# A change to a kernel

A Trainium2 kernel in raw Bass. Each change is traced through the code before it is run; then its result is given, and at the end why.

## The inputs

From the reference program:

~~~python
D_MODEL = 1024
BATCH = 1
SEQ = 1024
DEPTH = 1
DEC_BATCH = 8
DEC_SEQ = 1
PAST_LEN = 4096
PAGE_SIZE = 128
N_META = 16
SSD_HEADS = 8
SSD_HEAD_DIM = 64
SSD_WIDTH = SSD_HEADS * SSD_HEAD_DIM
SSD_GROUPS = 2
D_STATE = 64
CONV_W = 4
CONV_DIM = SSD_WIDTH + 2 * SSD_GROUPS * D_STATE
SSD_CHUNK = 128
MLA_HEADS = 8
QK_NOPE = 64
QK_ROPE = 32
QK_DIM = QK_NOPE + QK_ROPE
V_DIM = 64
MLA_WIDTH = MLA_HEADS * V_DIM
Q_LORA = 384
KV_LORA = 256
ROPE_THETA = 10000.0
Q_BLOCK = 128
ATTN_SCALE = QK_DIM ** -0.5
D_FF = -(-8 * D_MODEL // (3 * 256)) * 256
EPS = 1e-6
IN_COLS = SSD_WIDTH + CONV_DIM + SSD_HEADS + Q_LORA + KV_LORA + QK_ROPE
IN_SPLITS = (SSD_WIDTH, SSD_WIDTH + CONV_DIM, SSD_WIDTH + CONV_DIM + SSD_HEADS,
             SSD_WIDTH + CONV_DIM + SSD_HEADS + Q_LORA, IN_COLS - QK_ROPE)
kernel_name = 'hybrid_ssd_mla_meta_decoder_step'
~~~

The reference program's inputs, by name, type and shape:

~~~text
x_prompt: float32 [1, 1024, 1024]
x_sample: float32 [8, 1, 1024]
cache_kv_latent: float32 [1, 320, 128, 256]
cache_k_rope: float32 [1, 320, 128, 32]
state_conv: float32 [1, 8, 3, 768]
state_ssm: float32 [1, 8, 8, 64, 64]
page_table: int32 [8, 32]
meta_tokens: float32 [16, 1024]
attn_norm_g: float32 [1, 1024]
w_in: float32 [1, 1024, 1960]
conv_w: float32 [1, 4, 768]
conv_b: float32 [1, 768]
dt_bias: float32 [1, 8]
a_log: float32 [1, 8]
d_skip: float32 [1, 8]
ssd_norm_g: float32 [1, 512]
q_norm_g: float32 [1, 384]
w_uq: float32 [1, 384, 768]
kv_norm_g: float32 [1, 256]
w_ukv: float32 [1, 256, 1024]
q_head_g_nope: float32 [1, 64]
q_head_g_rope: float32 [1, 16]
k_head_g_nope: float32 [1, 64]
k_head_g_rope: float32 [1, 16]
mla_out_g: float32 [1, 512]
w_out: float32 [1, 1024, 1024]
ffn_norm_g: float32 [1, 1024]
w_gate: float32 [1, 1024, 2816]
w_up: float32 [1, 1024, 2816]
w_down: float32 [1, 2816, 1024]
~~~

## The kernel

This version passes the check below. Parts that the changes do not touch are left out, as marked.

~~~python
import math
from contextlib import ExitStack
import concourse.bass as bass
from concourse import mybir
F32 = mybir.dt.float32
F32R = mybir.dt.float32r
I32 = mybir.dt.int32
ALU = mybir.AluOpType
ACT = mybir.ActivationFunctionType
AXX = mybir.AxisListType.X
RMAX = bass.bass_isa.ReduceOp.max
ds = bass.ds
P = 128
D = 1024
KD = D // P
META = 16
SEQ = 1024
T = META + SEQ
NS = 8
TOK = T + NS
NT = SEQ // P
ODD = META + NS
SH, SP_, SN, SG = 8, 64, 64, 2
SW = SH * SP_
CONV = SW + 2 * SG * SN
CT = CONV // P
H, NOPE, ROPE, VD = 8, 64, 32, 64
HALF = ROPE // 2
QK = NOPE + ROPE
# ... lines 30 to 33 left out
N_DQ, N_KV = SH + QL, KL + ROPE
# ... lines 35 to 39 left out
KM = (SW + H * VD) // P
# ... lines 41 to 47 left out
        self.sem, self.name, self.base, self.n, self.loop = sem, name, 0, 0, None
# ... lines 49 to 64 left out
def bc(ap, n, axis):
    shape = list(ap.shape)
    shape.insert(axis, n)
    return ap.unsqueeze(axis).to_broadcast(shape)
def by_head(ap, width):
    return ap.rearrange("p (h d) -> p h d", d=width)
def tiles_block(nc, a, s, regions, loads):
    ctx = ExitStack()
    sb = lambda name, shape, dt=F32: ctx.enter_context(nc.sbuf_tensor("t_" + name, shape, dt))
    sems = []
    def sem(name):
        sems.append(nc.alloc_semaphore("t_" + name))
        return sems[-1]
    N_A, N_B, BEFORE = N_DQ + N_KV, SW + CONV, 5
    KQ, KV = QL // P, KL // P
    ps = ctx.enter_context(nc.psum_tensor("t_ps", [P, 8, 512], F32))
# ... lines 81 to 87 left out
    view = kept.views()
    ys, stout, xbcn = view("t_ys", [P, SW]), view("t_stout", [P, 2, P]), view("t_xbcn", [P, CONV])
    view = kept.views()
    rp, cq, junk_cl = view("t_rp", [P, 4, H, HALF]), view("t_cq", [P, QL]), view("t_junk_cl", [P, QL + KL])
    view = first.views()
    w1_hi, w1_lo = view("t_w1_hi", [P, KD, N_A], F32R), view("t_w1_lo", [P, KD, N_A], F32R)
    w1_raw = first.views(KD * N_A)("t_w1_raw", [P, KD, N_A])
    view = ups.views()
    uq_hi, ukv_hi = view("t_uq_hi", [P, KQ, H * QK], F32R), view("t_ukv_hi", [P, KV, H * (NOPE + VD)], F32R)
    uq_lo, ukv_lo = view("t_uq_lo", [P, KQ, H * QK], F32R), view("t_ukv_lo", [P, KV, H * (NOPE + VD)], F32R)
    view = ups.views(KQ * H * QK + KV * H * (NOPE + VD))
    uq_raw, ukv_raw = view("t_uq_raw", [P, KQ, H * QK]), view("t_ukv_raw", [P, KV, H * (NOPE + VD)])
    view = first.views()
    w2_hi1 = view("t_w2_hi1", [P, KD - BEFORE, N_B], F32R)
    raw = [view(f"t_raw{i}", [P, CT, 3 + P]) for i in range(2)]
    z = [view(f"t_z{i}", [P, SW]) for i in range(2)]
    zex, conv, ex = view("t_zex", [P, SW]), view("t_conv", [P, CT, P]), view("t_ex", [P, CT, P])
# ... lines 105 to 116 stand in the diff
    gqk, gk = sb("gqk", [QK, 1]), sb("gk", [QK, 1])
    ident, upper = sb("ident", [P, P]), sb("upper", [P, P])
# ... lines 119 to 125 stand in the diff
    xh = [sb(f"xh{i}", [P, KD, P], F32R) for i in range(2)]
    xl = [sb(f"xl{i}", [P, KD, P], F32R) for i in range(2)]
# ... lines 128 to 134 left out
    view = squares.views()
    qsq, ksq, junk = view("t_qsq", [P, H, QK]), view("t_ksq", [P, H, NOPE]), squares.views()("t_junk", [P, D])
    qT, kT = sb("qT", [QK, H, P]), sb("kT", [QK, H, P])
    V, DT, DTZ, ACS, EACS, DEC, DLAST = range(7)
    AV, U, W, LN, W1, DIN = range(6)
    LAST = NT
    weights = [sem(f"weights{i}") for i in range(KD)]
    gain_loaded, smalls, up_loaded, taps_loaded = [sem(n) for n in "gain_loaded smalls up_loaded taps_loaded".split()]
    x_loaded = [sem(f"x_loaded{i}") for i in range(2)]
# ... lines 144 to 158 stand in the diff
    stored, last_stored = loads.stored, loads.last_stored
    dve_steps, pool_steps = Steps(sem("dve_steps"), "dve"), Steps(sem("pool_steps"), "pool")
    def out(ins, name):
        ins.then_inc(S[name], 1)
    def after(eng, name, n):
        if n > 0:
            eng.wait_ge(S[name], n)
# ... lines 166 to 170 left out
    def chunk(t):
        return META if t == 0 else P
    def high_x(t):
        return xh0 if t == 0 else xh[t % 2]
    def low_x(t):
# ... lines 176 to 181 stand in the diff
    @block.sync
    def _(sp):
# ... lines 184 to 200 left out
        def store_latents(t):
            data("cl_normed", t + 1)
            for lo, hi, at, prompt in pieces(t):
                dst = a["kv_latent_prompt"][0, 0, at:at + hi - lo, :] if prompt else a["kv_latent_sample"][0, :, 0, :]
                sp.dma_start(dst, lat[lo:hi, :]).then_inc(stored["lat"], 16)
            data("kr_done", t + 1)
            for lo, hi, at, prompt in pieces(t):
                dst = a["k_rope_prompt"][0, 0, at:at + hi - lo, :] if prompt else a["k_rope_sample"][0, :, 0, :]
                sp.dma_start(dst, kr[t % 2][lo:hi, :]).then_inc(stored["kr"], 16)
        def store_x(t):
            sp.wait_ge(S["xl_done1"], t + 1)
            sp.dma_start(s["xh"][t - 1], xh[t % 2][:, :, :].bitcast(F32)).then_inc(xT_stored, 16)
            sp.dma_start(s["xl"][t - 1], xl[t % 2][:, :, :].bitcast(F32)).then_inc(xT_stored, 16)
        def load_turned(t):
            sp.dma_start(xh[t % 2][:, :, :].bitcast(F32), s["xh"][t - 1]).then_inc(xT_loaded[t % 2], 16)
            sp.dma_start(xl[t % 2][:, :, :].bitcast(F32), s["xl"][t - 1]).then_inc(xT_loaded[t % 2], 16)
        def store_heads(t):
            data("v_copied", t + 1)
            for lo, hi, at, _ in pieces(t):
                sp.dma_start(s["v"][at:at + hi - lo, :], v[lo:hi, :]).then_inc(stored["v"], 16)
# ... lines 221 to 226 left out
            for lo, hi, at, _ in pieces(t):
                sp.dma_start(s["kT"][:, :, at:at + hi - lo].rearrange("h d t -> d h t"),
                             kT[:, :, lo:hi]).then_inc(stored["kT"], 16)
            data("qT_copied1", t + 1)
# ... lines 231 to 236 stand in the diff
            sp.dma_start(w1_raw[:, kd, :], a["w_in"][0, kd * P:(kd + 1) * P, N_B:IN]).then_inc(weights[kd], 16)
        small = lambda dst, src: sp.dma_start(dst, src).then_inc(smalls, 16)
        small(dt_b[:, :], a["dt_bias"].to_broadcast([P, SH]))
# ... lines 240 to 242 left out
        for dst, name in ((gqk, "q"), (gk, "k")):
# ... lines 244 to 249 left out
        taps = lambda dst, src: sp.dma_start(dst, src).then_inc(taps_loaded, 16)
        taps(neg_a[:, :], a["a_log"].to_broadcast([P, SH]))
        taps(d_skip[:, :], a["d_skip"].to_broadcast([P, SH]))
        load_x(3)
        for t in range(NT + 1):
            store_latents(t)
            if t < LAST:
                store_x(t + 1)
            if t < KD:
                load_w2(t)
            if t == LAST:
                sp.wait_ge(S["kv_ready"], LAST + 1)
                taps(sconv[0:CW0, :], a["state_conv"][0].rearrange("b k c -> (b k) c"))
                taps(sconv[CW0:CW0 + 4, :], a["conv_w"][0])
# ... lines 264 to 267 left out
            if t == LAST - 1:
                sp.wait_ge(S["kv_ready"], LAST)
                sp.wait_ge(xT_stored, 32 * (LAST - 1))
# ... lines 271 to 277 stand in the diff
        sp.dma_start(a["conv_sample"][0, :, 0:2, :], a["state_conv"][0, :, 1:3, :]).then_inc(last_stored, 16)
        sp.dma_start(a["conv_sample"][0, :, 2, :], xbcn[META:ODD, :]).then_inc(last_stored, 16)
        sp.wait_ge(S["z_silu"], 1)
# ... lines 281 to 285 left out
        for t in range(1, NT + 1):
# ... lines 287 to 292 stand in the diff
                    sp.wait_ge(stored[n], 16 * (NT + 2))
# ... lines 294 to 298 left out
            sp.dma_start(s["ys"][at:at + n, :], ys[0:n, :]).then_inc(stored["ys"], 16)
# ... lines 300 to 302 left out
        sp.dma_start(s["ys"][META + (LAST - 1) * P:T, :], ys[:, :]).then_inc(stored["ys"], 16)
# ... lines 304 to 311 left out
    def _(pool):
# ... lines 313 to 351 left out
        def head_rstd(t):
            R = rows(t)
            pool.wait_ge(S["qk_sums"], t + 1)
            pool.wait_ge(S["kr_squared"], t + 1)
# ... lines 356 to 369 stand in the diff
            after(pool, "yo_ready", t)
            out(pool.tensor_tensor(out=cz[:, :, 0:R], in0=bc(conv[:, CT - 1, 0:R], SG, 1), in1=gmask[:, :, 0:R],
                                   op=ALU.mult), "cz_ready")
        def decayed(t):
            C = chunk(t)
            pool.wait_ge(S["seg_exp"], t + 1)
            pool.wait_ge(S["cb_taken"], t + 1)
            for g in range(SG):
                own = seg[t % 2][0:C, 4 * g:4 * g + 4, 0:C]
                ins = pool.tensor_tensor(out=own, in0=own, in1=bc(cbm[0:C, g, 0:C], 4, 1), op=ALU.mult)
            out(ins, "att_ready")
        def weighted(t):
            C = chunk(t)
            pool.wait_ge(S["xdt_ready"], t + 1)
            if t == 0:
                pool.wait_ge(S["dec_done"], 1)
# ... lines 386 to 391 left out
        def y_norm(t):
            C = chunk(t)
# ... lines 394 to 418 left out
        pool.wait_ge(S["kv_ready"], LAST + 1)
# ... lines 420 to 441 stand in the diff
    @block.scalar
    def _(act):
        act.preload_act_table_set("natural_log_exp_and_others")
        act.dma_start(attn_g[:, :], a["attn_norm_g"].rearrange("o (k p) -> p (o k)", p=P)).then_inc(gain_loaded, 16)
        def copy(dst, src, name):
            out(act.activation(dst, src, ACT.Copy), name)
# ... lines 448 to 466 left out
        def high_w2(kd):
            act.wait_ge(weights[kd], 32)
            if kd == BEFORE:
                act.wait_ge(S["kv_ready"], LAST + 1)
            out(act.activation(w2_hi(kd), w2_raw[:, kd, :], ACT.Copy, scale=attn_g[:, kd:kd + 1]), "w2_hi")
# ... lines 472 to 484 left out
        def high_latents(t):
            R = rows(t)
            for j, n in ((0, 4), (1, 1)):
                act.wait_ge(S[f"clT_ready{j}"], t + 1)
                copy(clh[:, 4 * j:4 * j + n, 0:R], turned(j, n, R), f"clh_done{j}")
        def copy_keys(t):
            R = rows(t)
            free(act, "kT", t)
            for j, b in ((0, 4), (1, 5)):
                act.wait_ge(S[f"kT_ready{j}"], t + 1)
                copy(kT[:, 4 * j:4 * j + 4, 0:R], ps[0:QK, b, 0:4 * R].rearrange("p (h r) -> p h r", r=R), f"kT_copied{j}")
# ... lines 496 to 523 left out
        def keep_raw(t):
# ... lines 525 to 530 left out
            copy(raw[t % 2][:, 4:6, 3:3 + R], ps[:, 1, 256:256 + 2 * R].rearrange("p (k r) -> p k r", r=R), "raw_copied1")
        def first_tap(t):
# ... lines 533 to 542 stand in the diff
            R = rows(t)
            act.wait_ge(S["z_ready"], t + 1)
            after(act, "y_done", t - 1)
            act.activation(z[t % 2][0:R, :], ps[0:R, 2, :], ACT.Copy, scale=0.5)
            after(act, "z_silu", t)
            out(act.activation(zex[0:R, :], ps[0:R, 2, :], ACT.Tanh, scale=0.5), "z_tanh")
# ... lines 549 to 555 stand in the diff
            own = seg[t % 2][0:C, :, 0:C]
            out(act.activation(own, own, ACT.Exp), "seg_exp")
# ... lines 558 to 565 left out
        def square_y(t):
            C = chunk(t)
            act.wait_ge(S["y_done"], t + 1)
            w = SW // SG
            for g in range(SG):
                ins = act.activation(junk_y[0:C, g * w:(g + 1) * w], y[0:C, g * w:(g + 1) * w], ACT.Square,
                                     scale=w ** -0.5, accum_out=sty[0:C, g:g + 1])
# ... lines 573 to 577 left out
        for kd in range(KD):
# ... lines 579 to 587 left out
        high_latents(0)
        for n in range(KV):
            copy(ukv_hi[:, n, :], ukv_raw[:, n, :], "ukv_hi")
        for t in range(NT):
            if t > 0:
                copy_keys(t - 1)
                high_latents(t)
            if t + 2 <= LAST:
                square_x(t + 2)
            if 1 <= t < 1 + BEFORE:
                high_w2(t - 1)
            square_queries(t + 1)
            copy_queries(t)
            copy_values(t)
            square_heads(t)
            square_latents(t + 1)
            if t + 2 <= LAST:
                high_rows(t + 2)
        copy_keys(LAST - 1)
        high_w2(BEFORE)
        high_latents(LAST)
        for kd in range(BEFORE + 1, KD):
            high_w2(kd)
        act.wait_ge(taps_loaded, 16 * 2)
        out(act.activation(neg_a[:, :], neg_a[:, :], ACT.Exp), "a_exp")
        act.wait_ge(S["dt_taken"], LAST + 1)
# ... lines 614 to 622 stand in the diff
        act.wait_ge(S["sconv_ready"], 1)
        turned_taps = ps[:, 3, P:P + CT * N_TAPS].rearrange("p (c r) -> p c r", c=CT)
# ... lines 625 to 631 left out
        act.wait_ge(S["acs_ready"], 1)
        flat = lambda i, d=dts: d[:, i, :, :].rearrange("p t h -> p (t h)")
# ... lines 634 to 639 stand in the diff
        for t in range(NT + 1):
# ... lines 641 to 647 left out
            if t < LAST:
# ... lines 649 to 651 left out
                copy_z(t + 1)
                exp_seg(t + 1)
# ... lines 654 to 659 stand in the diff
            R = rows(t)
# ... lines 661 to 672 left out
        def low_w2(kd):
            dve.wait_ge(S["w2_hi"], kd + 1)
            out(dve.scalar_tensor_tensor(out=w2_lo[:, kd, :], in0=w2_raw[:, kd, :], scalar=attn_g[:, kd:kd + 1],
                                         in1=w2_hi(kd).bitcast(F32), op0=ALU.mult, op1=ALU.subtract), "w2_lo")
# ... lines 677 to 688 left out
        def low_latents(t):
            R = rows(t)
            for j, n in ((0, 4), (1, 1)):
                dve.wait_ge(S[f"clh_done{j}"], t + 1)
                out(dve.tensor_tensor(out=cll[:, 4 * j:4 * j + n, 0:R], in0=turned(j, n, R),
                                      in1=clh[:, 4 * j:4 * j + n, 0:R].bitcast(F32), op=ALU.subtract), f"cll_done{j}")
        def keep_queries(t):
            R = rows(t)
            free(dve, "qT", t)
            for j, b in ((0, 6), (1, 7)):
                dve.wait_ge(S[f"qT_ready{j}"], t + 1)
                out(dve.tensor_scalar(qT[:, 4 * j:4 * j + 4, 0:R], ps[0:QK, b, 0:4 * R].rearrange("p (h r) -> p h r", r=R),
                                      gqk[:, 0:1], None, ALU.mult), f"qT_copied{j}")
# ... lines 702 to 721 left out
        def convolve(t):
            R, C, odd = rows(t), chunk(t), t == 0
            own_raw = raw[t % 2]
            if odd:
                dve.wait_ge(S["halo_clear"], 1)
                dve.wait_ge(S["sconv_copied"], 1)
                dve.wait_ge(S["raw_copied1"], t + 1)
            else:
                dve.wait_ge(S["tap_done"], t)
            for kk in range(0 if odd else 1, 4):
                for j in range(CT):
                    parts = [(0, C, own_raw[:, j, kk:kk + C])]
                    if odd:
# ... lines 735 to 741 stand in the diff
                            ins = dve.scalar_tensor_tensor(out=o, in0=src, scalar=conv_w[:, j, kk:kk + 1], in1=o,
                                                           op0=ALU.mult, op1=ALU.add)
                if kk < 3:
                    dve_steps(dve, ins)
# ... lines 746 to 761 stand in the diff
            out(dve.scalar_tensor_tensor(out=dtt[:, W1, :, :], in0=dtt[:, W, :, :], scalar=-1.0, in1=dtt[:, U, :, :],
                                         op0=ALU.add, op1=ALU.subtract), "dt_w")
        def steps_done():
            dve.wait_ge(S["dt_ln"], 1)
            dve.wait_ge(S["dt_w"], 1)
# ... lines 767 to 770 left out
            for dst, src, R in ((dta_s[:, :], dts[0:ODD, DT, 0, :], ODD), (dts[0:META, DTZ, 0, :], dts[0:META, DT, 0, :], META)):
# ... lines 772 to 781 stand in the diff
            dve.wait_ge(S["acs_taken"], 1)
# ... lines 783 to 793 stand in the diff
            dve.wait_ge(S["yo_ready"], t + 1)
# ... lines 795 to 801 left out
            dve.wait_ge(S["z_silu"], t + 1)
            out(dve.tensor_tensor(out=y[0:C, :], in0=y[0:C, :], in1=z[t % 2][0:C, :], op=ALU.mult), "y_done")
        def norm_y(t):
            C = chunk(t)
            dve.wait_ge(S["y_rstd"], t + 1)
            if t > 0:
                dve.wait_ge(stored["ys"], t * 16)
# ... lines 809 to 825 left out
        def scaled(t):
            C = chunk(t)
# ... lines 828 to 831 left out
        def masked(t):
            C = chunk(t)
            dve.wait_ge(S["cb_ready"], t + 1)
# ... lines 835 to 840 left out
        for kd in range(KD):
# ... lines 842 to 855 left out
        for n in range(KV):
            dve.wait_ge(S["ukv_hi"], n + 1)
            out(dve.tensor_tensor(out=ukv_lo[:, n, :], in0=ukv_raw[:, n, :], in1=ukv_hi[:, n, :].bitcast(F32), op=ALU.subtract),
                "ukv_lo")
        for t in range(NT):
            if t > 0:
                keep_queries(t - 1)
                low_latents(t)
            if t + 2 <= LAST:
                norm_x(t + 2)
            if 1 <= t < 1 + BEFORE:
                low_w2(t - 1)
            take_steps(t + 1)
            head_sums(t)
            norm_heads(t)
            norm_latents(t + 1)
            if t + 2 <= LAST:
                low_rows(t + 2)
        keep_queries(LAST - 1)
        low_w2(BEFORE)
        low_latents(LAST)
        for kd in range(BEFORE + 1, KD):
            low_w2(kd)
        steps_from(0)
        steps_done()
        head_sums(LAST)
        norm_heads(LAST)
        keep_queries(LAST)
# ... lines 884 to 904 left out
    def _(pe):
        def product(dst, lhsT, rhs, name):
            for n, (l, r) in enumerate(zip(lhsT, rhs)):
                ins = pe.matmul(dst, l, r, start=(n == 0), stop=(n == len(lhsT) - 1))
            if name:
                out(ins, name)
        def split_product(dst, hi, lo, w_hi, w_lo, name, before=None):
# ... lines 912 to 919 left out
        def turn(dst, srcs, name):
            for d, src in zip(dst, srcs):
                ins = pe.transpose(d, src, ident[0:src.shape[0], 0:src.shape[0]])
            out(ins, name)
# ... lines 924 to 978 left out
        def turn_heads(t):
            R = rows(t)
            pe.wait_ge(S["k_normed"], t + 1)
            pe.wait_ge(S["q_copied"], t + 1)
            for j, b in ((0, 4), (1, 5)):
                turn([ps[0:QK, b, n * R:(n + 1) * R] for n in range(4)],
                     [k[0:R, 4 * j + n, :] for n in range(4)], f"kT_ready{j}")
            pe.wait_ge(S["q_normed"], t + 1)
            for j, b in ((0, 6), (1, 7)):
                turn([ps[0:QK, b, n * R:(n + 1) * R] for n in range(4)],
                     [q[0:R, 4 * j + n, :] for n in range(4)], f"qT_ready{j}")
# ... lines 990 to 1012 left out
        def turn_xbc(t):
# ... lines 1014 to 1017 left out
                pe.wait_ge(S["sconv_copied"], 1)
# ... lines 1019 to 1032 stand in the diff
            pe.wait_ge(S["yd_taken"], t + 1)
            product(ps[:, 4, :], [bn[0:C, 0:P]], [xw[0:C, :]], "st_ready")
        def turn_conv(t):
            R = rows(t)
            pe.wait_ge(S["conv_silu"], t + 1)
# ... lines 1038 to 1041 left out
            if t == 0:
                pe.wait_ge(S["din_done"], 1)
            turn([ps[0:R, 5, n * P:(n + 1) * P] for n in range(nb)], [conv[:, 4 + n, 0:R] for n in range(nb)], "bT_ready")
        def outer(t):
            C = chunk(t)
            pe.wait_ge(S["cz_ready"], t + 1)
            pe.wait_ge(S["bn_copied"], t + 1)
            product(ps[0:C, 5, 2 * P:2 * P + 2 * C], [conv[:, 4, 0:C]], [cz[:, :, 0:C]], "cb_ready")
        def scan_outputs(t):
            C = chunk(t)
# ... lines 1052 to 1065 left out
        hi, lo = stationary(0)
        for kd in range(KD):
            pe.wait_ge(S["w1_lo"], kd + 1)
            for bank, c0, c1, name in ((2, 0, N_DQ, "dq_ready"), (3, N_DQ, N_A, "kv_ready")):
                for l, r in ((hi, w1_hi), (hi, w1_lo), (lo, w1_hi)):
                    ins = pe.matmul(ps[0:ODD, bank, 0:c1 - c0], l[kd], r[:, kd, c0:c1],
                                    start=(kd == 0 and l is hi and r is w1_hi), stop=(kd == KD - 1 and l is lo))
                if kd == KD - 1:
                    out(ins, name)
        for t in range(NT + 1):
            if t > 0:
                turn_heads(t - 1)
            turn_latents(t)
            if t < LAST:
                project_queries(t + 1)
            else:
                project_z(0)
            up_queries(t)
            up_latents(t)
            if t < LAST:
                project_latents(t + 1)
            if t + 2 <= LAST:
# ... lines 1088 to 1094 left out
        pe.wait_ge(S["dt_done"], 1)
        pe.wait_ge(S["kT_copied1"], LAST + 1)
        n = (NT + 1) * SH
        flat = dts[:, DTZ, :, :].rearrange("p t h -> p (t h)")
# ... lines 1099 to 1107 stand in the diff
            if t >= 1:
                state_in(t - 1)
# ... lines 1110 to 1116 stand in the diff
            scan_outputs(t)
# ... lines 1118 to 1138 left out
        sb = lambda name, shape: ctx.enter_context(nc.sbuf_tensor("r_" + name, shape, F32))
        self.mix_g, self.ffn_g, self.mhalf, self.eps = sb("mix_g", [P, KM]), sb("ffn_g", [P, KD]), sb("mhalf", [P, 2]), sb("eps", [P, 2])
        self.ident = self.w_lo.views(KM * D)("ident", [P, P])
class Arena:
# ... lines 1143 to 1146 left out
    def views(self, at=0):
        def view(name, shape, dt=F32):
            nonlocal at
            begin, at = at, at + (math.prod(shape[1:]) + 7) // 8 * 8
            assert at <= self.size, (name, at, self.size)
            return self.nc.alloc_sbuf_tensor_at(name, shape, dt, offset=self.base + 4 * begin)
        return view
class QkvLoads:
    EARLY = NT + 1
    def __init__(self, nc, ctx, s, regions):
# ... lines 1157 to 1160 left out
        sem = lambda name: ctx.enter_context(nc.semaphore(name))
        self.loaded = [sem(f"a_loaded{t}") for t in range(5)]
        self.stored = {n: sem("t_stored_" + n) for n in "ys lat kr qT kT v".split()}
# ... lines 1164 to 1168 left out
    def load(self, sp, t):
# ... lines 1170 to 1172 left out
        sp.dma_start(self.k[:, :, cols], self.s["kT"][:, :, cols].rearrange("h d t -> d h t")).then_inc(done, 16)
        sp.dma_start(self.q[:, :, cols], self.s["qT"][:, :, cols].rearrange("h d t -> d h t")).then_inc(done, 16)
        sp.dma_start(self.v[0:n, self.slot(t), :], self.s["v"][cols, :]).then_inc(done, 16)
class OutWeights:
    def __init__(self, nc, ctx, regions):
        sem = lambda name: ctx.enter_context(nc.semaphore("w_" + name))
        self.raw = regions.w_lo.views()("w_raw", [P, KM, D])
        self.hi, self.lo = regions.w_hi.views()("w_hi", [P, KM, D], F32R), regions.w_lo.views()("w_lo", [P, KM, D], F32R)
        rows = regions.rows.views()
        self.ys = [rows(f"m_ys{i}", [P, SW]) for i in range(2)]
# ... lines 1183 to 1187 left out
    def load_rows(self, sp, s, i, t):
        R, row, att_row = (NS, T, SEQ) if t == 0 else (P, (t - 1) * P + META, (t - 1) * P)
        sp.dma_start(self.ys[i % 2][0:R, :], s["ys"][row:row + R, :]).then_inc(self.rows_loaded[i % 2], 16)
        sp.dma_start(self.at[i % 2][0:R, :], s["att"][att_row:att_row + R, :]).then_inc(self.rows_loaded[i % 2], 16)
    def high(self, act, k):
        act.activation(self.hi[:, k, :], self.raw[:, k, :], ACT.Copy).then_inc(self.hi_done, 1)
# ... lines 1194 to 1197 left out
    def wait_low(self, pe, k):
        own = self.lo_by_dve if k in self.lo_by_dve else self.lo_by_pool
        pe.wait_ge(self.lo_done[k in self.lo_by_dve], own.index(k) + 1)
class Pages:
    def __init__(self, nc, ctx, a, s, regions):
        sb = lambda name, shape, dt=F32: ctx.enter_context(nc.sbuf_tensor("p_" + name, shape, dt))
        sem = lambda name: ctx.enter_context(nc.semaphore("p_" + name))
# ... lines 1205 to 1233 left out
def attention_block(nc, s, pages, regions, qkv):
    ctx = ExitStack()
    sb = lambda name, shape, dt=F32: ctx.enter_context(nc.sbuf_tensor("a_" + name, shape, dt))
    sems = []
    def sem(name):
        sems.append(nc.alloc_semaphore("a_" + name))
        return sems[-1]
    HT = 4
    QT = 32
# ... lines 1243 to 1248 left out
    K = len(units)
# ... lines 1250 to 1254 left out
    for t in range(NT):
        own = [n for n in range(K) if units[n][0] == t]
# ... lines 1257 to 1261 left out
    ps = ctx.enter_context(nc.psum_tensor("a_ps", [P, 8, 512], F32))
    flat = ps[:, :, :].rearrange("p b c -> p (b c)")
# ... lines 1264 to 1280 left out
        sem(n) for n in ("consts", "scores_ready", "max_ready", "exp_done")]
# ... lines 1282 to 1285 left out
    dve_steps = Steps(sem("dve_steps"), "attention dve")
# ... lines 1287 to 1295 left out
    def places(n):
        t, heads = units[n]
        W = (t + 1) * P
        per = max(1, 512 // W)
        return [1536 * (n % 2) + (i // per) * 512 + (i % per) * W for i in range(len(heads))], W
    def blocks_of(n):
        t, heads = units[n]
# ... lines 1303 to 1479 left out
        def turn(n):
            pe.wait_ge(exp_done, n + 1)
            for g in range(2):
                if n >= 1:
                    pe.wait_ge(copied[g], first_turns(n) - 1 if g == 0 else n)
                if not is_tail(n):
                    t = units[n][0]
                    cols = [(i * (t + 1) + b) * P for i, h, b in blocks_of(n)[g]]
                else:
                    cols = [(g * 4 + b) * P for b in range(4)]
                for c, lo in enumerate(cols):
                    ins = pe.transpose(ps[:, 6 + g, c * P:(c + 1) * P], prob[n % 2][:, lo:lo + P], ident[:, :])
                ins.then_inc(turned[g], 1)
# ... lines 1493 to 1557 left out
        sem = lambda name: ctx.enter_context(nc.semaphore("s_" + name))
# ... lines 1559 to 1569 left out
        self.ones8, self.ones, self.sel = tail("s_b_ones8", [H, P]), tail("s_b_ones", [P, 1]), tail("s_b_sel", [P, H])
# ... lines 1571 to 1583 left out
        self.S = {n: sem(n) for n in names}
        self.pool_steps, self.dve_steps = Steps(sem("pool_steps"), "samples pool"), Steps(sem("dve_steps"), "samples dve")
    def out(self, ins, name):
        ins.then_inc(self.S[name], 1)
# ... lines 1588 to 1599 left out
        for dst, n in ((self.gq, "q"), (self.gk, "k")):
# ... lines 1601 to 1607 left out
        for row, src in ((self.M_, self.m_all), (self.L_, self.l_all)):
# ... lines 1609 to 1630 left out
        self.out(act.activation(pair, pair, ACT.Exp, scale=SCALE), "merge_exp")
# ... lines 1632 to 1636 left out
        S, ps, ssq, sraw, rs, steps = self.S, self.ps, self.ssq[p], self.sraw[p], self.rs, self.dve_steps
# ... lines 1638 to 1677 left out
        S, steps, row = self.S, self.dve_steps, lambda i: self.mg[:, i, :]
# ... lines 1679 to 1729 left out
    sb = lambda name, shape, dt=F32: ctx.enter_context(nc.sbuf_tensor("s_b_" + name, shape, dt))
    sem = lambda name: ctx.enter_context(nc.semaphore("s_" + name))
    HP = d.HP
    BH = NS * SH
    ps = d.ps
# ... lines 1735 to 1759 left out
    S, pool_steps, dve_steps = d.S, d.pool_steps, d.dve_steps
# ... lines 1761 to 1763 left out
    def after(eng, name, n):
        if not (isinstance(n, int) and n <= 0):
            eng.wait_ge(S[name], n)
# ... lines 1767 to 2031 left out
        def turn(b, p, g):
            gg = d.group_of(b, g)
            pe.wait_ge(lat_loaded[p][g], (b - p + 2) * (GP * 16))
            page = lambda j, lo, hi: latn[p][:, GP * g + j, lo:hi]
            for bank in range(2):
                after(pe, "l_done", 2 * gg + bank - 1)
                for c in range(2):
                    for j in range(2):
                        at = (c * 2 + j) * P
                        ins = pe.transpose(ps[:, bank, at:at + P], page(2 * bank + j, c * P, (c + 1) * P), pages.ident[:, :])
                out(ins, "t_ready")
            after(pe, "tc_copied", gg)
            out(pe.transpose(ps[:, 2, 0:P], krn[p][:, GP * g:GP * (g + 1), :].rearrange("p j d -> p (j d)"), pages.ident[:, :]), "tc_ready")
# ... lines 2045 to 2106 left out
        sem = lambda name: ctx.enter_context(nc.semaphore("u_" + name))
        self.halves = regions.arena(ctx, "halves", 4 * KM * P)
        at_first, at_second = self.halves.views(), regions.w_hi.views()
        self.raw = regions.rows.views()("gu_raw", [P, 2, KD, P])
        self.hi, self.lo = [], []
        for i, view in enumerate((at_first, at_second)):
# ... lines 2113 to 2126 left out
    sb = lambda name, shape, dt=F32: ctx.enter_context(nc.sbuf_tensor("m_" + name, shape, dt))
    sem = lambda name: ctx.enter_context(nc.semaphore("m_" + name))
    ps = d.ps
    AW = H * VD
    LAST = NT
    mix_g, ffn_g, mhalf, eps, ident = regions.mix_g, regions.ffn_g, regions.mhalf, regions.eps, regions.ident
    ys, at = weights.ys, weights.at
# ... lines 2134 to 2145 left out
    S = {x: sem(x) for x in names}
    pool_steps, dve_steps = Steps(sem("pool_steps"), "mixing pool"), Steps(sem("dve_steps"), "mixing dve")
    block = ctx.enter_context(nc.Block())
    def out(ins, name):
        ins.then_inc(S[name], 1)
    def after(eng, name, count):
        if count > 0:
            eng.wait_ge(S[name], count)
# ... lines 2154 to 2386 left out
def ffn_block(nc, a, ps, h, nT_hi, nT_lo, up, regions):
    ctx = ExitStack()
    sb = lambda name, shape, dt=F32: ctx.enter_context(nc.sbuf_tensor("f_" + name, shape, dt))
    sem = lambda name: ctx.enter_context(nc.semaphore("f_" + name))
# ... lines 2391 to 2414 left out
    S = {x: sem(x) for x in names}
    dve_steps, pool_steps = Steps(sem("dve_steps"), "ffn dve"), Steps(sem("pool_steps"), "ffn pool")
    block = ctx.enter_context(nc.Block())
    def out(ins, name):
        ins.then_inc(S[name], 1)
# ... lines 2420 to 2630 left out
        down(PARTS - 1, 0)
    ctx.close()
# ... lines 2633 to 2639 stand in the diff
    with nc.allow_non_contiguous_dma(reason="small vectors into columns"):
# ... lines 2641 to 2690 left out
~~~

## The check

Each version is built for the chip and then run in the instruction-level simulator with its race detector on. The run must end, and the outputs must be finite and agree with the reference within bounds. A version can fail by a data race, a semaphore race, a deadlock, NaN or inf, wrong values, a read of memory that it has not written, or a refusal by the build. The simulator fills memory that was never written with NaN and refuses most reads of bytes that still belong to an earlier tile. The race detector takes semaphore waits and drains, with what follows from them, as order. Queue order serves between TensorE's matmuls and transposes, except in the row-tile case below; on another engine it does not order a compute instruction's write after an earlier compute instruction's read, whatever the distance. It also counts as data races, when nothing orders them, two engines on one PSUM bank and 32-partition quadrant, reads included; two matmuls from different row tiles of one tiling mode into one bank and quadrant; and two Pool instructions in which different Q7 cores both read or both write the same 16 partitions, the cores being counted from each operand's start partition. A wait on an engine's compute instruction covers its earlier compute instructions. Most reads of SBUF or PSUM bytes last written under another tensor's name are refused, padding included.

## Change 1, to the kernel above

~~~diff
--- before.py
+++ after.py
@@ -105,12 +105,11 @@
     xs, xdt = view("t_xs", [P, SW]), view("t_xdt", [P, SW])
     sconv, dtt = view("t_sconv", [N_TAPS, CONV]), view("t_dtt", [P, 6, NT + 1, SH])
     view = ups.views()
-    ud_hi, ud_lo = view("t_ud_hi", [P, SH, P], F32R), view("t_ud_lo", [P, SH, P], F32R)
     seg = [view(f"t_seg{i}", [P, SH, P]) for i in range(2)]
     cbm, bn, cz = view("t_cbm", [P, SG, P]), view("t_bn", [P, 2 * P]), view("t_cz", [P, SG, P])
     xw, dx, y, junk_y = [view("t_" + n, [P, SW]) for n in "xw dx y junk_y".split()]
     gmask, state, sT = view("t_gmask", [P, SG, P]), view("t_state", [P, 4 * SP_]), view("t_sT", [P, CT, N_TAPS])
-    ones, ones_r = view("t_ones", [P, P]), view("t_ones_r", [P, P], F32R)
+    ones, acsT = view("t_ones", [P, P]), view("t_acsT", [(NT + 1) * SH, P])
     attn_g, qn_g = sb("attn_g", [P, KD]), sb("qn_g", [P, KQ])
     kvn_g, cs = sb("kvn_g", [P, KL]), sb("cs", [P, NT + 1, 2 * HALF])
     dt_b, neg_a, d_skip = sb("dt_b", [P, SH]), sb("neg_a", [P, SH]), sb("d_skip", [P, SH])
@@ -119,7 +118,6 @@
     mhalf, eps = sb("mhalf", [P, 2 * H]), sb("eps", [P, 2 * H])
     conv_w, conv_b = sT[:, :, CW0:CW0 + 4], sT[:, :, CW0 + 4]
     dts = sb("dts", [P, 7, NT + 1, SH])
-    dta_hi, dta_lo = sb("dta_hi", [P, (NT + 1) * SH], F32R), sb("dta_lo", [P, (NT + 1) * SH], F32R)
     dta_s = sb("dta_s", [ODD, SH])
     stx, stc, sty, stq = sb("stx", [P, 4]), sb("stc", [P, 4]), sb("sty", [P, 4]), sb("stq", [P, 5 * H])
     xh0, xl0 = sb("xh_odd", [P, KD, ODD], F32R), sb("xl_odd", [P, KD, ODD], F32R)
@@ -144,15 +142,16 @@
     sample_loaded = sem("sample_loaded")
     xT_stored, xT_loaded = sem("xT_stored"), [sem(f"xT_loaded{i}") for i in range(2)]
     odd_qk, odd_stored = sem("odd_qk"), sem("odd_stored")
+    acs_stored, acs_spread = sem("acs_stored"), [sem(f"acs_spread{i}") for i in range(2)]
     names = """consts a_exp w1_hi w1_lo w2_hi w2_lo uq_hi uq_lo ukv_hi ukv_lo gains
     x_squared x_rstd x_normed xT_ready0 xT_ready1 xh_done0 xh_done1 xl_done0 xl_done1
     dq_ready kv_ready dq_squared kv_squared kr_taken dt_taken cl_rstd cl_normed clT_ready0 clT_ready1
     clh_done0 clh_done1 cll_done0 cll_done1 q_ready kvu_ready q_copied kn_squared v_copied kr_done kr_squared
     q_roped q_squared qk_sums qk_rstd kn_taken k_normed q_normed kT_ready0 kT_ready1 qT_ready0 qT_ready1
     kT_copied0 kT_copied1 qT_copied0 qT_copied1
-    masks dt_abs dt_exp dt_w dt_ln dt_done dta_split acs_ready acs_taken din_done dec_done
+    masks dt_abs dt_exp dt_w dt_ln dt_done acs_ready acs_taken acsT_ready acsT_copied din_done dec_done
     xbc_ready xbc_copied xbcT_ready0 xbcT_ready1 sconv_ready sconv_copied raw_copied0 raw_copied1 z_ready z_tanh z_silu
-    halo_clear halo_done tap_done conv_done conv_tanh conv_silu cz_ready ud_ready bc_ready seg_done seg_exp
+    halo_clear halo_done tap_done conv_done conv_tanh conv_silu cz_ready seg_done seg_exp
     xs_ready bT_ready bn_copied xs_copied xdt_ready cb_ready cb_taken att_ready xw_ready dx_ready
     yd_ready yo_ready yo_taken yd_taken y_done y_squared y_rstd y_normed st_ready state_done stout_ready stout_copied""".split()
     S = {n: sem(n) for n in names}
@@ -176,6 +175,7 @@
         return xl0 if t == 0 else xl[t % 2]
     def w2_hi(kd):
         return w2_hi0[:, kd, :] if kd < BEFORE else w2_hi1[:, kd - BEFORE, :]
+    summed = ps[:, 6:8, :].rearrange("p b n -> p (b n)")[:, 0:CT * P].rearrange("p (c r) -> p c r", c=CT)
     def turned(bank, n, R):
         return ps[:, bank, 0:n * R].rearrange("p (k r) -> p k r", r=R)
     block = ctx.enter_context(nc.Block())
@@ -231,6 +231,11 @@
             for lo, hi, at, _ in pieces(t):
                 sp.dma_start(s["qT"][:, :, at:at + hi - lo].rearrange("h d t -> d h t"),
                              qT[:, :, lo:hi]).then_inc(stored["qT"], 16)
+        def spread_acs(t):
+            if t >= 2:
+                sp.wait_ge(S["yd_ready"], t - 1)
+            sp.dma_start(seg[t % 2][:, :, :].rearrange("p h i -> p (h i)"),
+                         s["acs"][t:t + 1, :].to_broadcast([P, SH * P])).then_inc(acs_spread[t % 2], 16)
         load_x(0)
         load_x(1)
         for kd in range(KD):
@@ -271,7 +276,11 @@
                 load_turned(1)
         sp.wait_ge(xT_stored, 32 * LAST)
         load_turned(2)
-        sp.wait_ge(S["dt_done"], 1)
+        sp.wait_ge(S["acsT_copied"], 1)
+        sp.dma_start(s["acs"].rearrange("t (h i) -> (t h) i", h=SH), acsT[:, :]).then_inc(acs_stored, 16)
+        sp.wait_ge(acs_stored, 16)
+        spread_acs(0)
+        spread_acs(1)
         sp.dma_start(s["s_dt"], dts[META:ODD, DT, 0, :]).then_inc(odd_stored, 16)
         sp.dma_start(s["s_dta"], dta_s[META:ODD, :]).then_inc(odd_stored, 16)
         sp.wait_ge(S["xbc_copied"], 1)
@@ -287,6 +296,8 @@
             if t + 2 <= LAST:
                 sp.wait_ge(S["z_ready"], t + 1)
                 load_turned(t + 2)
+            if t + 1 <= LAST:
+                spread_acs(t + 1)
             if t == LAST:
                 sp.wait_ge(S["z_ready"], LAST + 1)
                 for n in ("qT", "kT", "v"):
@@ -356,14 +367,6 @@
             pool_steps(pool, pool.tensor_tensor(out=stq[0:R, H:2 * H], in0=stq[0:R, H:2 * H],
                                                 in1=stq[0:R, 4 * H:4 * H + 1].to_broadcast([R, H]), op=ALU.add))
             out(rstd(stq[0:R, 2 * H:4 * H], stq[0:R, 0:2 * H]), "qk_rstd")
-        def spread_steps(t):
-            C = chunk(t)
-            after(pool, "bc_ready", t)
-            pool.wait_ge(S["dta_split"], 1)
-            for dst, src in ((ud_hi, dta_hi), (ud_lo, dta_lo)):
-                ins = pool.tensor_tensor(out=dst[:, :, 0:C], in0=bc(upper[:, 0:C], SH, 1),
-                                         in1=bc(src[:, t * SH:(t + 1) * SH].bitcast(F32), C, 2), op=ALU.mult)
-            out(ins, "ud_ready")
         def mask_c(t):
             R = rows(t)
             pool.wait_ge(S["conv_silu"], t + 1)
@@ -420,22 +423,17 @@
         out(pool.memset(raw[0][:, :, 0:3], 0.0), "halo_clear")
         pool.wait_ge(S["kvu_ready"], LAST + 1)
         pool.memset(ones[:, :], 1.0)
-        pool.memset(ones_r[:, :].bitcast(F32), 1.0)
         pool.memset(state[:, :], 0.0)
         pool_steps(pool, pool.memset(gmask[:, :, :], 0.0))
         pool_steps(pool, pool.memset(gmask[0:SN, 0, :], 1.0))
         out(pool.memset(gmask[SN:P, 1, :], 1.0), "masks")
         pool.wait_ge(S["masks"], 1)
-        spread_steps(0)
-        spread_steps(1)
         mask_c(0)
         for t in range(NT + 1):
             if t >= 1:
                 y_norm(t - 1)
             decayed(t)
             weighted(t)
-            if t + 2 <= LAST:
-                spread_steps(t + 2)
             if t < LAST:
                 mask_c(t + 1)
         y_norm(LAST)
@@ -533,10 +531,9 @@
             after(act, "raw_copied1", t + 1)
             copy(raw[t % 2][:, :, 0:3], raw[1 - t % 2][:, :, P:P + 3], "halo_done")
             act.wait_ge(S["halo_done"], t + 1)
-            act.wait_ge(S["cb_ready"], t)
-            act.wait_ge(S["cz_ready"], t)
+            act.wait_ge(S["conv_silu"], t)
             for j in range(CT):
-                ins = act.activation(conv[:, j, :], raw[t % 2][:, j, 0:P], ACT.Identity, scale=conv_w[:, j, 0:1],
+                ins = act.activation(summed[:, j, :], raw[t % 2][:, j, 0:P], ACT.Identity, scale=conv_w[:, j, 0:1],
                                      bias=conv_b[:, j:j + 1])
             out(ins, "tap_done")
         def copy_z(t):
@@ -549,7 +546,7 @@
         def tanh_conv(t):
             R = rows(t)
             act.wait_ge(S["conv_done"], t + 1)
-            out(act.activation(ex[:, :, 0:R], conv[:, :, 0:R], ACT.Tanh), "conv_tanh")
+            out(act.activation(ex[:, :, 0:R], summed[:, :, 0:R], ACT.Tanh), "conv_tanh")
         def exp_seg(t):
             C = chunk(t)
             act.wait_ge(S["seg_done"], t + 1)
@@ -614,9 +611,9 @@
         out(act.activation(dtt[:, AV, :, :], dts[:, V, :, :], ACT.Abs), "dt_abs")
         act.wait_ge(S["dt_abs"], 1)
         out(act.activation(dtt[:, U, :, :], dtt[:, AV, :, :], ACT.Exp, scale=-1.0), "dt_exp")
-        copy_z(0)
         act.wait_ge(S["dt_w"], 1)
         out(act.activation(dtt[:, LN, :, :], dtt[:, W, :, :], ACT.Ln), "dt_ln")
+        copy_z(0)
         copy_queries(LAST)
         copy_values(LAST)
         square_heads(LAST)
@@ -634,6 +631,8 @@
         act.activation(flat(EACS), ps[:, 5, 0:n], ACT.Exp)
         act.activation(flat(ACS), ps[:, 5, 0:n], ACT.Copy)
         out(act.activation(flat(DLAST), ps[:, 5, n:2 * n], ACT.Exp), "acs_taken")
+        act.wait_ge(S["acsT_ready"], 1)
+        copy(acsT[:, :], ps[0:n, 5, 2 * P:3 * P], "acsT_copied")
         act.wait_ge(S["din_done"], 1)
         out(act.activation(flat(DEC), flat(DIN, dtt), ACT.Exp), "dec_done")
         exp_seg(0)
@@ -654,6 +653,7 @@
         square_y(LAST)
         act.wait_ge(S["stout_ready"], 1)
         copy(stout[:, :, :], ps[:, 5, 0:2 * P].rearrange("p (b n) -> p b n", b=2), "stout_copied")
+        act.preload_act_table_set("natural_log_exp_and_others")
     @block.vector
     def _(dve):
         def norm_x(t):
@@ -735,7 +735,7 @@
                         own = own_raw[:, j, 3 + META:3 + ODD] if kk == 3 else sT[:, j, 0:CW0].rearrange("p (b k) -> p b k", k=3)[:, :, kk]
                         parts.append((META, ODD, own))
                     for lo, hi, src in parts:
-                        o = conv[:, j, lo:hi]
+                        o = summed[:, j, lo:hi]
                         if kk == 0:
                             ins = dve.tensor_scalar(o, src, conv_w[:, j, 0:1], conv_b[:, j:j + 1], ALU.mult, ALU.add)
                         else:
@@ -746,16 +746,16 @@
             out(ins, "conv_done")
             if odd:
                 out(dve.tensor_copy(raw[0][:, :, P:P + 3], raw[0][:, :, META:META + 3]), "halo_done")
-        def gate(dst, tanh):
-            return dve.scalar_tensor_tensor(out=dst, in0=tanh, scalar=1.0, in1=dst, op0=ALU.add, op1=ALU.mult)
+        def gate(dst, tanh, src):
+            return dve.scalar_tensor_tensor(out=dst, in0=tanh, scalar=1.0, in1=src, op0=ALU.add, op1=ALU.mult)
         def silu_conv(t):
             R = rows(t)
             dve.wait_ge(S["conv_tanh"], t + 1)
-            out(gate(conv[:, :, 0:R], ex[:, :, 0:R]), "conv_silu")
+            out(gate(conv[:, :, 0:R], ex[:, :, 0:R], summed[:, :, 0:R]), "conv_silu")
         def silu_z(t):
             R = rows(t)
             dve.wait_ge(S["z_tanh"], t + 1)
-            out(gate(z[t % 2][0:R, :], zex[0:R, :]), "z_silu")
+            out(gate(z[t % 2][0:R, :], zex[0:R, :], z[t % 2][0:R, :]), "z_silu")
         def steps_from(t):
             dve.wait_ge(S["dt_exp"], 1)
             dve_steps(dve, dve.tensor_scalar(dtt[:, W, :, :], dtt[:, U, :, :], 1.0, None, ALU.add))
@@ -772,10 +772,6 @@
                 dve.scalar_tensor_tensor(out=dst, in0=src, scalar=-1.0, in1=neg_a[0:R, :], op0=ALU.mult, op1=ALU.mult)
             out(dve.scalar_tensor_tensor(out=dts[:, DTZ, 1:, :], in0=dts[:, DT, 1:, :], scalar=-1.0, in1=bc(neg_a[:, :], NT, 1),
                                          op0=ALU.mult, op1=ALU.mult), "dt_done")
-            dve.wait_ge(S["dt_done"], 1)
-            flat = dts[:, DTZ, :, :].rearrange("p t h -> p (t h)")
-            dve_steps(dve, dve.tensor_copy(dta_hi[:, :], flat))
-            out(dve.tensor_tensor(out=dta_lo[:, :], in0=flat, in1=dta_hi[:, :].bitcast(F32), op=ALU.subtract), "dta_split")
         def decays():
             n = (NT + 1) * SH
             flat = lambda i, d=dts: d[:, i, :, :].rearrange("p t h -> p (t h)")
@@ -783,11 +779,10 @@
             out(dve.tensor_tensor(out=flat(DIN, dtt), in0=ps[:, 5, n:2 * n], in1=flat(ACS), op=ALU.subtract), "din_done")
         def segments(t):
             C = chunk(t)
-            dve.wait_ge(S["bc_ready"], t + 1)
-            every = ps[0:C, 6:8, 0:4 * C].rearrange("p b (h i) -> p b h i", i=C)
+            dve.wait_ge(acs_spread[t % 2], 16 * (t // 2 + 1))
             for h in range(SH):
-                ins = dve.tensor_scalar(seg[t % 2][0:C, h, 0:C], every[:, h // 4, h % 4, :], dts[0:C, ACS, t, h:h + 1], 0.0,
-                                        ALU.subtract, ALU.min)
+                own = seg[t % 2][0:C, h, 0:C]
+                ins = dve.tensor_scalar(own, own, dts[0:C, ACS, t, h:h + 1], 0.0, ALU.subtract, ALU.min)
             out(ins, "seg_done")
         def outputs(t):
             C = chunk(t)
@@ -1019,14 +1014,6 @@
             turn([ps[:, 3, n * R:(n + 1) * R] for n in range(4)], [xbcn[0:R, n * P:(n + 1) * P] for n in range(4)], "xbcT_ready0")
             turn([ps[:, 1, 256 + n * R:256 + (n + 1) * R] for n in range(2)],
                  [xbcn[0:R, n * P:(n + 1) * P] for n in range(4, CT)], "xbcT_ready1")
-        def spread(t):
-            C = chunk(t)
-            pe.wait_ge(S["ud_ready"], t + 1)
-            after(pe, "seg_done", t)
-            for b in range(2):
-                heads = slice(4 * b, 4 * b + 4)
-                product(ps[:, 6 + b, 0:4 * C], [ones_r[:, :]] * 2, [ud_hi[:, heads, 0:C], ud_lo[:, heads, 0:C]],
-                        "bc_ready" if b else None)
         def state_in(t):
             C = chunk(t)
             pe.wait_ge(S["xw_ready"], t + 1)
@@ -1099,9 +1086,8 @@
         pe.wait_ge(S["masks"], 1)
         product(ps[:, 5, 0:n], [upper[:, :]], [flat], None)
         product(ps[:, 5, n:2 * n], [ones[:, :]], [flat], "acs_ready")
-        pe.wait_ge(S["qT_copied1"], LAST + 1)
-        pe.wait_ge(S["qT_copied0"], LAST + 1)
-        spread(0)
+        pe.wait_ge(S["acs_taken"], 1)
+        turn([ps[0:n, 5, 2 * P:3 * P]], [dts[:, ACS, :, :].rearrange("p t h -> p (t h)")], "acsT_ready")
         for t in range(NT + 1):
             if t < LAST:
                 project_xbc(t + 1)
@@ -1110,7 +1096,6 @@
             turn_conv(t)
             if t < LAST:
                 turn_xbc(t + 1)
-                spread(t + 1)
             outer(t)
             if t < LAST:
                 project_z(t + 1)
@@ -2633,7 +2618,7 @@
 def program(nc, a):
     d = lambda name, shape: nc.dram_tensor(name, shape, F32, kind="Internal").ap()
     s = {
-        "ys": d("s_ys", (TOK, SW)), "v": d("s_v", (TOK, SW)), "xh": d("s_xh", (NT, P, KD, P)), "xl": d("s_xl", (NT, P, KD, P)), "qT": d("s_qT", (H, QK, TOK)), "kT": d("s_kT", (H, QK, TOK)),
+        "ys": d("s_ys", (TOK, SW)), "v": d("s_v", (TOK, SW)), "xh": d("s_xh", (NT, P, KD, P)), "xl": d("s_xl", (NT, P, KD, P)), "acs": d("s_acs", (NT + 1, SH * P)), "qT": d("s_qT", (H, QK, TOK)), "kT": d("s_kT", (H, QK, TOK)),
         "s_z": d("s_z", (NS, SW)), "s_x": d("s_x", (NS, SW)), "s_bc": d("s_bc", (NS, 2 * P)),
         "att": d("s_att", (SEQ + NS, H * VD)), "s_dt": d("s_dt", (NS, SH)), "s_dta": d("s_dta", (NS, SH)), "s_y": d("s_y", (NS, SW)), "s_q": d("s_q", (NS, H, QK)), "s_k": d("s_k", (NS, H, QK)),
     }
~~~

### Trace

1. Hunks in order.
- Views: `ud_hi`, `ud_lo`, `ones_r` go; `acsT` [72, 128] is added in `ups`; `seg` and later views move down.
- `dta_hi`, `dta_lo` go.
- New semaphores `acs_stored`, `acs_spread[0..1]`, `acsT_ready`, `acsT_copied`; `dta_split`, `ud_ready`, `bc_ready` go.
- `summed`: PSUM banks 6 and 7 flattened, columns 0:768 (CT = 6).
- SP `spread_acs(t)`: broadcast DMA of `s["acs"][t]` into `seg[t % 2]`.
- SP: wait on `dt_done` becomes `acsT_copied`; store of `acsT`; spreads 0, 1.
- SP loop: `spread_acs(t + 1)`.
- Pool: `spread_steps` and the `ones_r` memset go.
- ACT `first_tap`: waits `cb_ready`, `cz_ready` become `conv_silu`; writes `summed`.
- `tanh_conv` reads `summed`.
- `copy_z(0)` moves after the Ln.
- ACT copies bank 5 columns 256:384 to `acsT`.
- A table preload ends ACT.
- DVE `convolve` accumulates in `summed`; `gate` takes a source; `silu_conv` writes `conv`.
- DVE split of `dta` goes; `segments` works in place on `seg`.
- PE `spread` goes, with waits `qT_copied0/1`; a transpose into bank 5 is added.
- DRAM `s_acs` [9, 1024].

2. Are the new operands legal? `summed[:, j, :]` covers flat columns 128j to 128j+127, so j = 0..3 lie in bank 6 and j = 4, 5 in bank 7. The DVE tap has `out=o, in0=src, in1=o`: one tensor input from PSUM, `src` and the scalar in SBUF. `gate` has `in0=ex` in SBUF and `in1=summed`. The Trainium skill, PSUM — Partial Sum Buffer, allows VectorE at most one PSUM tensor input and 4-byte writes; both hold with fp32. The transpose takes [128, 72] and writes `ps[0:72, 5, 256:384]`, inside one bank. The store maps 72 rows of 128 onto [9, 1024]. Shapes agree.

3. Is `acsT` written before it is read? ACT writes all 72 × 128, increments `acsT_copied`; SP waits for it, stores, waits `acs_stored >= 16`, then spreads. Each spread writes the whole `seg` slot under its own name. The dropped wait on `dt_done` follows from the chain `dt_done` → PE products → `acs_taken` → `acsT_ready` → `acsT_copied`. The `ups` bytes were last read by PE in `up_latents(LAST)`; Pool waits `kvu_ready`, and PE waits `masks` before the products, so the same chain covers the reuse.

4. Counts on `acs_spread`. Spreads run for t = 0, 1, then t + 1 = 2..8. Slot 0 receives t = 0, 2, 4, 6, 8; `segments(8)` waits 16 × 5 = 80, which matches. `segments(1)` waits 16, `segments(7)` 64. `spread_acs(2)` waits `yd_ready >= 1`, the product of tile 0 that consumes `seg[0]` after `att_ready`, `seg_exp` and `seg_done`. So the next increment follows the earlier wait, and one DMA per slot is in flight. The increment of `yd_ready` stands in the left-out `scan_outputs`.

5. Can the SP loop hang? At trip t SP waits `z_ready >= t + 1`, then `yd_ready >= t`. PE trip t − 1 gives both, `project_z(t)` then `scan_outputs(t - 1)`, which needs only spread t − 1, issued earlier. The place of `segments(t + 1)` in the DVE loop is left out; ACT calls `exp_seg(t + 1)` in trip t, needing spread t + 1 and hence `yd_ready >= t`, from the trip before. No cycle shows.

6. Bank 5, PE against ACT. The transpose waits `acs_taken`, ACT's last read of columns 0:144 before the copy. ACT's copy waits `acsT_ready`. That pair is ordered.

7. Bank 5, DVE against the new accesses. `decays` runs `dve.wait_ge(S["acs_taken"], 1)` and then reads `in0=ps[:, 5, n:2 * n]`, all four quadrants, ending in `din_done`. The PE transpose is released by the same `acs_taken` and writes bank 5, partitions 0..71, quadrants 0 to 2. Does PE wait for `din_done` first? The lines between the products and `turn` are printed whole: `masks`, two products, `acs_taken`, `turn`. PE's wait on `din_done` lies later, in `turn_conv(0)`. Does DVE wait for PE? `decays` has the single wait on `acs_taken`; `acsT_ready` and `acsT_copied` are new names, and the diff gives DVE no wait on either. An earlier DVE wait cannot imply the transpose unless through a changed chain: `segments(0)` waits `acs_spread[0]`, which follows `acsT_copied`. If `segments(0)` precedes `decays()` on DVE, the read is ordered after both new accesses. The call order, lines 884 to 904, is left out. The printed hints: `segments` reads `dts[ACS]` with no wait on `acs_taken` of its own, and its old wait `bc_ready` came from `spread(0)`, which had no wait on `acs_taken`. So in the passing code `segments(0)` can only have been ordered after ACT's write of `ACS` by the wait inside `decays`. `decays()` therefore precedes `segments(0)`. The DVE read and the PE write share bank 5 with nothing between them; disjoint columns do not help, since the same page counts collisions by bank and quadrant. ACT's copy also precedes its `din_done` wait, a second unordered pair on bank 5.

8. Bank 5 afterwards. `turn_conv(0)` writes bank 5 columns 0:256 after `din_done` and `conv_silu >= 1`. `conv_silu` follows `tanh_conv(0)` on ACT; if that call stands after the `acsT` copy it covers it. Its place is left out.

9. Banks 6 and 7, first use. `keep_queries(LAST)` reads them on DVE; `convolve(0)` then writes `summed` on DVE. The removed PE waits `qT_copied0/1` guarded the old writer. `convolve(0)` waits `halo_clear`, `sconv_copied`, `raw_copied1`; none visibly follows `qT_copied1 >= 9`. Queue order does not order this write after the read, so a race is possible; lines 1014 to 1017 are left out. PE's transposes there are covered by the `qT_ready` waits.

10. Banks 6 and 7, steady state. `first_tap(t)` waits `conv_silu >= t`, DVE's last read of `summed`, which itself follows `conv_tanh`. DVE taps wait `tap_done >= t`; Tanh waits `conv_done`; `gate` waits `conv_tanh`. ACT and DVE alternate.

11. `conv` overwrite. `silu_conv(t)` now writes `conv`, read by `outer(t - 1)` and `mask_c(t - 1)`. The waits `cb_ready`, `cz_ready` left `first_tap`, and `silu_conv` gained none. `masked(t - 1)` waits `cb_ready >= t`, which follows `cz_ready`; it closes this only if it precedes `silu_conv(t)` in the left-out DVE loop.

12. Values. `seg[p, h, i]` becomes `acs[t, h, i]` minus `ACS[p, t, h]`, clipped at 0, the quantity the old `segments` formed. For t = 0 only 0:16 is used. Nothing printed changes the result.

13. Weighing. Step 7 gives two engines on bank 5 released by one semaphore with no wait between them, on every schedule the detector can see; steps 9 and 11 add possible races later. No refusal, hang or unwritten read precedes it. The forecast is a data race, a PSUM bank conflict between the new transpose and the read in `decays`.

Verdict before the run: it fails with a data race (chance of passing: 14 in 100).

### Result

The version failed with a data race.

~~~text
RaceCondition: Single-core race (core 0)
WRITE(t_ps) without proper synchronization with prior op READ(t_ps) which is DVE instruction #164, but this WRITE is only synchronized with DVE instructions through #163.
Prior Instruction I-1945 : DVE TensorScalarPtr wait:S[t_qT_ready0]>=9 out=[dt.float32@t_qT_set:[[1024, 96], [1, 512]]] in=[dt.float32@t_ps_set+3072:[[4096, 96], [1, 512]], dt.float32@t_gqk_set:[[1, 96], [1, 1]]] op0=AluOpType.mult reverse0=False op1=AluOpType.bypass reverse1=False apply_transpose=False is_tensor_scalar_addr=False is_scalar_tensor_tensor=False is_tensor_tensor_scan=False negate_second_output=False  update:S[t_qT_copied0]++1
Current Instruction I-1951 : DVE TensorScalarPtr wait:S[t_raw_copied1]>=1 out=[dt.float32@t_ps_set+3072:[[4096, 128], [1, 16]]] in=[dt.float32@t_raw0_71_set:[[786, 128], [1, 16]], dt.float32@t_sT_93_set+24:[[174, 128], [1, 1]], dt.float32@t_sT_93_set+28:[[174, 128], [29, 1]]] op0=AluOpType.mult reverse0=False op1=AluOpType.add reverse1=False apply_transpose=False is_tensor_scalar_addr=False is_scalar_tensor_tensor=False is_tensor_tensor_scan=False negate_second_output=False 
~~~

## Trying a fix

Step 9 found this: I-1945, DVE #164, reads bank 6 in `keep_queries(LAST)`; I-1951, `convolve(0)`, writes it after `raw_copied1`, covered only through #163. `convolve` needs `qT_copied1`, whose ninth count covers both reads. The patch also mends steps 7, 8 and 11.

~~~diff
--- before.py
+++ after.py
@@ -724,4 +724,5 @@
             own_raw = raw[t % 2]
             if odd:
+                dve.wait_ge(S["qT_copied1"], LAST + 1)
                 dve.wait_ge(S["halo_clear"], 1)
                 dve.wait_ge(S["sconv_copied"], 1)
@@ -752,4 +753,5 @@
             R = rows(t)
             dve.wait_ge(S["conv_tanh"], t + 1)
+            after(dve, "cb_ready", t)
             out(gate(conv[:, :, 0:R], ex[:, :, 0:R], summed[:, :, 0:R]), "conv_silu")
         def silu_z(t):
@@ -1028,5 +1030,5 @@
             nb = 2 if t == 0 else 1
             if t == 0:
-                pe.wait_ge(S["din_done"], 1)
+                pe.wait_ge(S["acsT_copied"], 1)
             turn([ps[0:R, 5, n * P:(n + 1) * P] for n in range(nb)], [conv[:, 4 + n, 0:R] for n in range(nb)], "bT_ready")
         def outer(t):
@@ -1087,5 +1089,5 @@
         product(ps[:, 5, 0:n], [upper[:, :]], [flat], None)
         product(ps[:, 5, n:2 * n], [ones[:, :]], [flat], "acs_ready")
-        pe.wait_ge(S["acs_taken"], 1)
+        pe.wait_ge(S["din_done"], 1)
         turn([ps[0:n, 5, 2 * P:3 * P]], [dts[:, ACS, :, :].rearrange("p t h -> p (t h)")], "acsT_ready")
         for t in range(NT + 1):
~~~

`qT_copied1 >= 9` covers both query copies. PE's transpose now follows `din_done`, which implies `acs_taken`, and `turn_conv(0)` follows ACT's copy. `cb_ready >= t` guards the overwrite of `conv` and implies `cz_ready`; `first_tap` used to wait on it, so no cycle is expected. The risks are that `decays()` rests on PE work placed after the transpose, or that a race in left-out lines now shows. Passing is likelier than not. Chance of passing: 80 in 100.

The patched version passed the check.

The run confirms that the reported race is gone and that nothing else fails in the check; the patched version was not run on a chip. The patch cures the fault. The hunks for steps 7, 8 and 11 were not run alone, and those for steps 8 and 11 guess at left-out lines, so the forms "mends" and "guards" are unproven for them. PE now waits for more: its transpose waits for `din_done`, and `turn_conv(0)` for ACT's copy.

## Why change 1 failed

The deciding rule is the check's: off TensorE, queue order does not order a compute instruction's write after an earlier compute instruction's read. In the passing kernel this tap wrote `conv` in SBUF, and the next writer of banks 6 and 7, `spread(0)`, stood behind PE's waits on `qT_copied1` and `qT_copied0` at `LAST + 1`; the change removed both.

Harm on a chip is unsettled: the Trainium skill, PSUM — Partial Sum Buffer, calls the VectorE queue strict FIFO and defines collisions between different engines, and its page VectorE: DVE Perf Modes warns of same-engine read-after-write, whereas this pair is a write after a read.

The trace in hindsight. The trace reached a data race mainly by another cause: step 13 ranked the bank 5 conflict of step 7 first. Step 9 named the reported pair and the removed `qT_copied0/1` waits but called it only "possible". Step 13 is false in "steps 9 and 11 add possible races later": the step 9 race was reported first, and it was certain under the check. Its forecast also names the wrong pair for the report, the transpose and the read in `decays`. The result settles that no left-out wait ordered that write. The bank 5 conflict of step 7 is likely real by the printed lines, but no run tested it alone: the first run stopped at the other pair, and the patched version orders both bank 5 pairs through `din_done`. It also adds waits for steps 8 and 11, and whether left-out lines already gave that order stays open. Steps 4, 5, 7, 8, 9 and 11 rested on left-out lines.

To carry over. When a change gives a PSUM bank a new writer and deletes the old one, list the waits that guarded the old writer and check that some wait or explicit drain, direct or through a chain, orders the new writer's first write after the bank's last reader. For this check that holds even when both stand on one engine, where the write touches bytes that the reader read.
